# A change to a kernel

A Trainium2 kernel in Tile. Each change is traced through the code before it is run; then its result is given, and at the end why.

## The inputs

From the reference program:

~~~python
D_MODEL = 1024
BATCH = 1
SEQ = 128
DEPTH = 1
DEC_BATCH = 1
DEC_SEQ = 512
PAST_LEN = 128
GRID_W = 64
EPS = 1e-6
CONV_W = 3
N_BRANCH = 4
D_A = 256
H_B = 4
DK_B = 64
DV_B = 64
DQK_B = H_B * DK_B
D_B = H_B * DV_B
HGRN_CHUNK = 32
H_C = 4
HD_C = 64
D_C = H_C * HD_C
NA_ROWS = 8
NA_COLS = 16
NA_QCB = NA_COLS
NA_KCB = 2 * NA_COLS
G_D = 4
D_D = 256
CHUNK_D = 128
D_FF = 2816
IN_SIZES = (D_A, D_A, D_A, DQK_B, DQK_B, DQK_B, D_B, D_B, D_C, D_C, D_C, D_D, D_D)
W_IN = sum(IN_SIZES)
IN_SPLITS = tuple(int(s) for s in np.cumsum(IN_SIZES)[:-1])
kernel_name = 'hybrid_gated_mixers_diffusion_step'
_drawn_inputs = setup_inputs
def setup_inputs(seed: int = 0) -> dict:
    key = jax.random.key(seed)
    ks = jax.random.split(key, 32)
    f32 = jnp.float32
    D = D_MODEL
    def nrm(i, shape, scale):
        return jax.random.normal(ks[i], shape, f32) * scale
    return {
        'x_prompt': nrm(0, (BATCH, SEQ, D), 1.0),
        'x_sample': nrm(1, (DEC_BATCH, DEC_SEQ, D), 1.0),
        'cache_k': nrm(2, (DEC_BATCH, DEPTH, H_C, PAST_LEN, HD_C), 1.0),
        'cache_v': nrm(3, (DEC_BATCH, DEPTH, H_C, PAST_LEN, HD_C), 1.0),
        'state_hgrn': nrm(4, (DEC_BATCH, DEPTH, 2, H_B, DK_B, DV_B), 0.5),
        'c': nrm(5, (DEC_BATCH, D), 1.0),
        'c_ctx': nrm(6, (D,), 1.0),
        'norm1_g': 1.0 + nrm(7, (DEPTH, D), 0.05),
        'norm2_g': 1.0 + nrm(8, (DEPTH, D), 0.05),
        'w_ada': nrm(9, (DEPTH, D, 6 * D), 0.5 * D ** -0.5),
        'b_ada': nrm(10, (DEPTH, 6 * D), 0.01),
        'w_in': nrm(11, (DEPTH, D, W_IN), D ** -0.5),
        'conv_a_w': nrm(12, (DEPTH, CONV_W, D_A), CONV_W ** -0.5),
        'conv_a_b': nrm(13, (DEPTH, D_A), 0.01),
        'hgrn_lb': nrm(14, (DEPTH, 2, DQK_B), 0.5),
        'hgrn_norm_g': 1.0 + nrm(15, (DEPTH, D_B), 0.05),
        'na_rpb': nrm(16, (DEPTH, H_C, 2 * NA_ROWS - 1, 2 * NA_COLS - 1), 0.1),
        'gmlp_norm_g': 1.0 + nrm(17, (DEPTH, D_D), 0.05),
        'gmlp_ws': nrm(18, (DEPTH, G_D, CHUNK_D, CHUNK_D), CHUNK_D ** -0.5),
        'gmlp_b': 1.0 + nrm(19, (DEPTH, G_D, CHUNK_D), 0.05),
        'w_br_a': nrm(20, (DEPTH, D_A, D), D_A ** -0.5),
        'w_br_b': nrm(21, (DEPTH, D_B, D), D_B ** -0.5),
        'w_br_c': nrm(22, (DEPTH, D_C, D), D_C ** -0.5),
        'w_br_d': nrm(23, (DEPTH, D_D, D), D_D ** -0.5),
        'w_gate': nrm(24, (DEPTH, D, N_BRANCH * D), D ** -0.5),
        'b_gate': nrm(25, (DEPTH, N_BRANCH * D), 0.01),
        'w_o': nrm(26, (DEPTH, D, D), D ** -0.5),
        'w_up': nrm(27, (DEPTH, D, 2 * D_FF), D ** -0.5),
        'ffn_conv_w': nrm(28, (DEPTH, CONV_W, 2 * D_FF), CONV_W ** -0.5),
        'ffn_conv_b': nrm(29, (DEPTH, 2 * D_FF), 0.01),
        'w_down': nrm(30, (DEPTH, D_FF, D), D_FF ** -0.5),
        'final_norm_g': 1.0 + nrm(31, (D,), 0.05),
    }
def setup_inputs(seed=0):
    import zlib
    import numpy as np
    out = dict(_drawn_inputs(seed))
    spreads = {}
    factors = {'cache_k': 5.01,
     'cache_v': 4.28,
     'state_hgrn': 8.0,
     'norm2_g': 3.999,
     'b_ada': 3.288,
     'conv_a_b': 47.643,
     'hgrn_norm_g': 8.0,
     'na_rpb': 64.0,
     'gmlp_norm_g': 6.602,
     'gmlp_b': 6.509,
     'b_gate': 8.0,
     'ffn_conv_b': 8.0}
    for name, (base, spread) in spreads.items():
        noise = np.random.default_rng([zlib.crc32(name.encode()), seed]).standard_normal(out[name].shape)
        drawn = base * np.exp(spread * noise) if base else spread * noise
        out[name] = __import__('jax').numpy.asarray(drawn.astype(out[name].dtype))
    for name, factor in factors.items():
        out[name] = (out[name] * factor).astype(out[name].dtype)
    return out
~~~

## The kernel

This version passes the check below. Parts that the changes do not touch are left out, as marked.

~~~python
from contextlib import ExitStack
import numpy as np
import concourse.bass as bass
import concourse.tile as tile
from concourse import mybir
from concourse._compat import with_exitstack
F32 = mybir.dt.float32
F32R = mybir.dt.float32r
U8 = mybir.dt.uint8
AF = mybir.ActivationFunctionType
ALU = mybir.AluOpType
AX = mybir.AxisListType
P = 128
HD = [4, 5, 2.1, 7, 2.2, 1.4, 1.5, 5, 2.0, 2, 11]
NPAIR = 22
# ... lines 16 to 23 left out
wh1b AT3 wh2b wl1b Q20 A4 rd3 wl2b P21 m13 ad4 m03 P22 xa3 AT4 A5 xb3 ha3 rd4 hb3 P30 m14 ad5 m04
Q11 lo3 xa4 AT5 Q12 P31 rd5 xb4 ha4 A6 m15 m05 hb4 xa5 lo4 P40 ad6 P32 xb5 ha5 A7 hb5 lo5 Q21 Q22
ad7 AT6 AT7 rd6 P41 rd7 m16 P42 m17 m06 m07 xa6 Q30 Q31 Q32 xa7 ha6 P50 P51 xb6 ha7 xb7 hb6 P52 hb7
# ... lines 27 to 32 stand in the diff
D = 1024
EPS = 1e-6
DFF = 2816
# ... lines 36 to 44 left out
def tile_step(ctx: ExitStack, tc: tile.TileContext, a: dict, outs: list, dbg=None):
    nc = tc.nc
    *o_y, o_ck, o_cv, o_st = outs
    PSUM = bass.MemoryType.PSUM
    const = ctx.enter_context(tc.tile_pool(name="const", bufs=1))
    big = ctx.enter_context(tc.tile_pool(name="big", bufs=1))
    wp = ctx.enter_context(tc.tile_pool(name="wp", bufs=3))
    rp = ctx.enter_context(tc.tile_pool(name="rp", bufs=3))
    gp = ctx.enter_context(tc.tile_pool(name="gp", bufs=4))
    dram = ctx.enter_context(tc.tile_pool(name="dram", bufs=1, space=bass.MemoryType.DRAM))
# ... lines 55 to 62 left out
    def step(j):
        try:
            j[0] = now[0] + (next(j[1]) or 0.0) * j[2]
# ... lines 66 to 76 left out
    def start(gen, delay=0.0, slack=1.0):
        jobs.append([now[0] + delay, gen, slack])
# ... lines 79 to 87 left out
    def nm(s):
        cnt[0] += 1
        return f"{s}_{cnt[0]}"
    def region(tag, shape, dt=F32):
        return big.tile(shape, dt, tag=tag, name=nm(tag))
    def pm():
        return psm.tile([P, 512], F32, tag="m", name=nm("m"))
# ... lines 95 to 106 left out
    ten, vec, pool, act, mm = nc.tensor, nc.vector, nc.gpsimd, nc.scalar.activation, nc.tensor.matmul
    ovec, opool, oact = Ordered(nc.vector), Ordered(nc.gpsimd), Ordered(nc.scalar).activation
    def dump(name, ap):
        if dbg is not None and name in dbg:
# ... lines 111 to 114 left out
    ones = const.tile([P, 32], F32, name="ones")
# ... lines 116 to 122 left out
    neghalf = const.tile([P, 20], F32, name="neghalf")
# ... lines 124 to 143 left out
    def modulate(f, x, eng=vec):
# ... lines 145 to 150 left out
    def ada_cols(fs, tag, homes, gap):
# ... lines 152 to 166 left out
        for f in fs:
            load(f + (1 if tag is not None else 2))
            raw = raws.pop(f)
            junk = gp.tile([P, D], mybir.dt.bfloat16, tag="gt", name=nm("junk"))
# ... lines 171 to 202 left out
    def feat(src, kt=8):
        raw = rp.tile([P, kt, P], F32, tag="raw", name=nm("raw"))
# ... lines 205 to 217 left out
    def rows(src, nk, nc_, tag=None, dma=False):
        raw = rp.tile([P, nk, nc_], F32, tag="raw", name=nm("raw"))
# ... lines 220 to 235 left out
    def gemm_half(o, c, w, k0, ks, kt, rh, rl, ticks=True):
# ... lines 237 to 251 left out
    R = {}
# ... lines 253 to 256 left out
    def evac_in(sec, n, ps):
# ... lines 258 to 283 left out
        elif sec in ("ac", "ax", "ab"):
# ... lines 285 to 298 left out
        elif sec in ("ck", "cq", "cv"):
            if sec == "cv":
                dst = need("G", "CG", [P, 1280])[:, n * T:(n + 1) * T]
            else:
                f = need("F", "CF", [P, 2560])
                o = 0 if sec == "ck" else 1280
                dst = f[:, o + n * T:o + (n + 1) * T]
# ... lines 306 to 308 left out
            for (b, r0, r1) in ((0, 0, 5), (1, 5, 8)):
                src = ps[:, b, 0:(r1 - r0) * 64].rearrange("p (r g c) -> p r g c", g=cg, c=cw)
                act(dv[:, r0:r1], src, AF.Copy, scale=sc)
            act(dst[:, TS:T], ps[:, 1, 192:320], AF.Copy, scale=sc)
    def hgrn():
# ... lines 314 to 316 left out
        at = region("MG0", [P, 2, 10, P])
# ... lines 318 to 356 left out
        for l in range(7):
# ... lines 358 to 365 left out
            W = 64 if l == 6 else 32
            ns = 320 // W
            for s0, par in ([(s_, r) for s_ in range(0, 10, ns) for r in range(2)] if l else ()):
                b = slice(64 * par, 64 * par + 64)
                m = pm()
                for i in range(s0, s0 + ns):
                    for g in range(P // W):
                        d, t0 = (0, W * g) if l < 5 else (1 - g % 2, W * (g ^ 1))
                        t0 += (i % 5) * P
                        k0 = i * P + W * g
# ... lines 376 to 503 left out
    def gmlp():
        du = R["DX0"][:, 0:1280]
        x1 = R["DX1"]
        vg, yt = x1[:, 0:1280], x1[:, 1280:2560]
# ... lines 508 to 547 left out
    def attn():
# ... lines 549 to 638 left out
        def s1(u):
            pr, n, _ = units_[u]
# ... lines 641 to 677 left out
        def s3(u):
            pr, n, _ = units_[u]
# ... lines 680 to 725 left out
    def tok_tile(sec, kh, w):
        if kh == 0:
            g0, g1 = pg(), pg()
            R[sec + "_ps"] = [g0[:, 0, :], g0[:, 1, :], g1[:, 0, :], g1[:, 1, :], pm()]
            if sec == "i":
                dst = need("E", "HE", [P, 2560])[:, 1280:2560]
            else:
                dst = region("X1", [P, 2560])
                R["DX1"] = dst
            R[sec + "_dst"] = dst
        dst = R[sec + "_dst"]
        for t in range(5):
            o = R[sec + "_ps"][t][:, 0:256]
            for k in range(4):
                ts = slice(t * P, (t + 1) * P)
                kx = kh * 4 + k
                for i, (x, h) in enumerate(((xhk, 0), (xlk, 0), (xhk, 1))):
                    mm(o, x(kx)[:, ts], w[:, h, k, :], start=(kx == 0 and i == 0), stop=(kx == 7 and i == 2))
                tick(0.33)
            if kh == 1:
                v = dst[:, t * 256:(t + 1) * 256]
                act(v, o, AF.Copy)
                if sec == "dv":
                    act(dst[:, 1280 + t * 256:1280 + (t + 1) * 256], v, AF.Square,
# ... lines 750 to 761 left out
    hdr = dram.tile([2, P, 4, T], F32, name="hdr")
# ... lines 763 to 766 left out
    ycd = dram.tile([P, 2, 2, T], F32, name="ycd")
    merged = []
    MHT = ["C", "A", "B", "D"]
    mh = {}
    def gate_tile(bi, n, w):
# ... lines 772 to 776 left out
        gt = gp.tile([P, T], F32, tag="gt", name=nm("gt"))
        gc = C_BG + GI[br] * 8 + n
        act(c2(gt), ps[:, :, 0:HC], AF.Sigmoid, bias=p1[:, gc:gc + 1])
        if n == 0:
# ... lines 781 to 786 stand in the diff
        pb = pg()
        gemm(pb, w, 8, 2, lambda k: y[:, 0, k, :], lambda k: y[:, 1, k, :])
        mg = merged[n // 4][:, n % 4, :]
        pbv = pb[:, :, 0:HC]
        if bi == 0:
            vec.tensor_tensor(c2(mg), pbv, c2(gt), ALU.mult)
        else:
            vec.tensor_tensor(c2(gt), pbv, c2(gt), ALU.mult)
            vec.tensor_tensor(mg, mg, gt, ALU.add)
    for bi in range(4):
        for n in range(8):
# ... lines 798 to 800 left out
            def ld_(bi=bi, n=n, br=br):
                return feat(a["w_gate"][GI[br] * 8 + n], 10)
            def cp(w, bi=bi, n=n):
# ... lines 804 to 809 stand in the diff
        nc.sync.dma_start(ycd, R["yc"].bitcast(F32))
        f = [region(t, [P, 2, 4, HC]) for t in "CB"]
        for c in range(2):
            for h in range(2):
                nc.sync.dma_start(f[c][:, h], hdr[h][:, :, c * HC:(c + 1) * HC])
# ... lines 815 to 820 stand in the diff
        for i, h, c in ((1, 0, 0), (2, 1, 0), (4, 1, 1), (3, 0, 1)):
            cs = slice(c * HC, (c + 1) * HC)
            gx["x"][i] = xh[:, 4 * h:4 * h + 4, cs], xl[h][:, :, cs]
        gx["t3"] = a12
        vec.tensor_tensor(a22, a21, a22, ALU.subtract)
        yield 1.5
        vec.tensor_tensor(a21, a11, a21, ALU.subtract)
        yield 1.5
        vec.tensor_tensor(a11, a22, a11, ALU.subtract)
        yield 1.5
        vec.tensor_tensor(a12, a12, a11, ALU.add)
        yield 1.5
        for i, x in ((6, a11), (5, a22), (7, a21)):
# ... lines 834 to 836 left out
    def g_split(i, x):
        h, l = gx["x"][i]
        act(h, x, AF.Copy)
        vec.tensor_tensor(l, x, h.bitcast(F32), ALU.subtract)
    def gp_id(p_):
        return PAIRS[p_]
    def gp_load(p_):
        bi, n = gp_id(p_)
        r = [rp.tile([P, 10, P], F32, tag="raw", name=nm("raw"))]
        r.append(region("G", [P, 10, P]) if p_ % 2 == 0 else rp.tile([P, 10, P], F32, tag="raw", name=nm("raw")))
# ... lines 847 to 849 left out
    def gunit(p_, i):
        if p_ % 2 == 0:
            return wp.tile([P, 5, 4, P], F32R, tag="w", name=nm("w"))
# ... lines 853 to 855 left out
    def low(w, x, h):
        ovec.tensor_tensor(w, x, h.bitcast(F32), ALU.subtract)
# ... lines 858 to 913 left out
    def g_merge(p_, i, pb):
        bi, n = gp_id(p_)
        n += 4 * i
        gt = gw[p_, "gt", i]
# ... lines 918 to 923 left out
        oact(o, x, AF.Sigmoid, bias=p1[:, gc:gc + 1])
# ... lines 925 to 929 left out
            ga = gw[p_, "gt", 0] = gp.tile([P, T], F32, tag="gt", name=nm("ga"))
            gb = gw[p_, "gt", 1] = gp.tile([P, T], F32, tag="gt", name=nm("gb"))
# ... lines 932 to 979 left out
        for p_ in range(GPAIR + 1):
# ... lines 981 to 996 left out
    x2t = []
    wo = {}
    st2 = const.tile([P, 4, 4], F32, name="st2")
    axs = [None]
    x2d = dram.tile([2, P, 4, T], F32, name="x2d")
# ... lines 1002 to 1005 left out
    def x2s(n, c):
        return x2t[n // 4][:, n % 4, c * HC:(c + 1) * HC]
    def add_out(ps, n, c, g, eng=None):
        x = x2s(n, c)
        for (t0, t1, v) in pieces(c):
            (eng or vec).scalar_tensor_tensor(x[:, t0:t1], ps[:, t0:t1], gcol[:, g, v, n % 8:n % 8 + 1], x[:, t0:t1],
                                              ALU.mult, ALU.add)
    def square(n, c, first, later=None):
        ax = axs[0]
        if first:
            oact(ax[:, c], x2s(n, c), AF.Square, scale=1.0 / 32)
            return
        q = gp.tile([P, HC], F32, tag="gt", name=nm("q"))
        oact(q, x2s(n, c), AF.Square, scale=1.0 / 32)
        add = lambda: ovec.tensor_tensor(ax[:, c], ax[:, c], q, ALU.add)
        if later is None:
            add()
        else:
            later.append(add)
    def stats_a(c, m):
        for j, t in enumerate((0, P, HC - P)):
            mm(m[:, 2 * j:2 * j + 2], axs[0][:, c, t:t + P], ones[:, 0:2], start=True, stop=True)
        pe(0.5)
    def stats_s(c, m):
        s = st2[:, c, 0:3]
        ovec.tensor_scalar(s, m[:, 0:6].rearrange("p (j v) -> p j v", v=2)[:, :, 0], EPS, None, ALU.add)
        opool.tensor_tensor(s, s, neghalf[:, 0:3], ALU.pow)
        return s
    def stats_d(c):
        dg = gp.tile([P, 3, P], F32, tag="gt", name=nm("dg"))
        ovec.tensor_tensor(dg, ident.unsqueeze(1).to_broadcast([P, 3, P]),
                           st2[:, c, 0:3].unsqueeze(2).to_broadcast([P, 3, P]), ALU.mult)
        return dg
# ... lines 1039 to 1041 left out
    def stats_c(dg, m):
        for j, (t, w) in enumerate(((0, P), (P, P), (2 * P, HC - 2 * P))):
            mm(m[:, t:t + w], onesf, dg[:, j, P - w:P], start=True, stop=True)
        pe(0.6)
# ... lines 1046 to 1067 left out
    def wo_mm(o, w, c, ks, first, last):
        for k in ks:
            for i, (hw, hx) in enumerate(((0, 0), (0, 1), (1, 0))):
                mm(o, w[:, hw, k, :], mh[k // 2][:, hx, k % 2, c * HC:(c + 1) * HC],
                   start=(first and k == ks[0] and i == 0), stop=(last and k == ks[-1] and i == 2))
            tick(0.44)
    def wo_end(o, n, c):
        add_out(o, n, c, 0)
        square(n, c, n == 0)
# ... lines 1077 to 1080 left out
    def wo_tile(n, w):
        if n == 0:
            start(up_early(), UE[2])
            axs[0] = region("G", [P, 2, HC])
            x2t.extend([region("E", [P, 4, T]), region("X0", [P, 4, T])])
            for i in range(2):
                pool.dma_start(x2t[i], a["x_t"][:, 4 * i:4 * i + 4])
# ... lines 1088 to 1101 left out
        if n == HOLD - 1:
# ... lines 1103 to 1106 left out
            nc.sync.dma_start(x2d[0], x2t[0])
# ... lines 1108 to 1111 left out
        nc.sync.dma_start(x2d[1][:, :, 0:HC], x2t[1][:, :, 0:HC])
        xw = hh["w"] = region("XH", [P, 4, 4, HC], F32R)
        sm, rb = pm(), pm()
        o = pm()[:, 0:HC]
        wo_mm(o, wo[5], 1, KO[0], True, False)
        stats_a(0, sm)
        dg = stats_b(0, sm)
# ... lines 1119 to 1123 left out
        stats_c(dg, rb)
        for q in range(2):
            normed(0, q, rb)
# ... lines 1127 to 1130 left out
        scaled(6, 1)
        wo_full(7, 1, w)
        scaled(7, 1)
# ... lines 1134 to 1140 stand in the diff
        r = []
        for h in range(2):
            if h == 1 and p_ % 2 == 1 and p_ > 1:
                r.append(region("G", [P, 2, 4, P]))
            else:
                r.append(rp.tile([P, 2, 4, P], F32, tag="raw", name=nm("raw")))
            nc.sync.dma_start(r[h], a["w_up"][p_, h])
        return r
    def unit(p_, i):
        tag = None if p_ % 2 else ("MG1" if p_ == 0 else "MG0", "E", "C")[i]
        if tag is None:
            return wp.tile([P, 5, 4, P], F32R, tag="w", name=nm("w"))
        return region(tag, [P, 5, 4, P], F32R)
    def up_ah(p_, raw):
        w = up[p_, "A"] = unit(p_, 0)
        oact(w[:, 0:2], raw, AF.Copy)
    def low_dma(w, x):
        oact(w, x, AF.Copy, scale=-1.0)
        opool.dma_start(w, x, accum_op=ALU.add)
    def up_al(p_, raw):
        w = up[p_, "A"]
        ovec.tensor_tensor(w[:, 2:4], raw, w[:, 0:2].bitcast(F32), ALU.subtract)
# ... lines 1163 to 1166 left out
    upd = dram.tile([4, P, 5, 4, P], F32, name="upd")
    def up_early():
# ... lines 1169 to 1171 left out
        rb = region("H", [P, 8, P])
        for r, p_, h in ((r2, 2, 0), (r3, 3, 0), (ra, 0, 0), (rb, 0, 1), (r1, 1, 0)):
# ... lines 1174 to 1181 left out
        for p_, r, tag in ((0, ra, "MG1"), (1, r1, "S0")):
            w = up[p_, "A"] = region(tag, [P, 4, 4, P], F32R)
# ... lines 1184 to 1186 left out
        b11, b21, b22, b12 = ra[:, 0:4], ra[:, 4:8], rb[:, 0:4], rb[:, 4:8]
# ... lines 1188 to 1198 left out
        for i, v in enumerate((q[3], b22)):
# ... lines 1200 to 1203 left out
        up[p_, u] = w
# ... lines 1205 to 1230 left out
    def prod(o, p_, i, first, part=None):
# ... lines 1232 to 1240 left out
        for k in range(4) if part is None else ():
            for j, (w, x) in enumerate(((wh, xh_), (wh, xl_), (wl, xh_))):
                mm(o, w[:, k, :], x[:, k, :], start=(first and k == 0 and j == 0),
                   stop=(k == 3 and j == 2), skip_group_check=True)
            tick(0.44)
    def up_start(p_):
        if p_ == 2 or p_ == 3:
            up[p_, "b"] = [pm()[:, 0:HC], None]
        else:
            g = pg()
            up[p_, "b"] = [g[:, 0, 0:HC], g[:, 1, 0:HC]]
        if p_ >= BRIDGE:
            prod(up[p_, "b"][0], p_, 1, True)
            first_copy(p_)
        b3 = up[p_, "b3"] = pm()[:, 0:HC]
        if p_ >= BRIDGE:
            prod(b3, p_, 2, True)
        else:
            for part in range(2):
                prod(up[p_, "b"][0], p_, 1, True, part)
# ... lines 1261 to 1265 left out
    def first_copy(p_):
        s1 = up[p_, "s1"] = gp.tile([P, HC], F32, tag="gt", name=nm("s1"))
        oact(s1, up[p_, "b"][0], AF.Copy)
    def first_sum(p_):
        ovec.tensor_tensor(ubuf(p_, 0)[:, 1:1 + HC], up[p_, "b3"], up[p_, "s1"], ALU.add)
    UW = 642
    def ubuf(p_, i):
        key = ("MG1", "X0")[i] + "u"
        if key not in fx:
            fx[key] = region(key[:-1], [P, 2560])
            for j in range(4):
                z = fx[key][:, UW * j:UW * j + 1]
                opool.memset(z, 0.0)
                if j < 3:
                    opool.memset(fx[key][:, UW * j + TS + 1:UW * j + TS + 2], 0.0)
# ... lines 1281 to 1292 left out
    def centre(p_, i):
        n = p_ + 22 * i
        z = up[p_, "z", i] = xz()[:, 641 * (zc[0] % 3):641 * (zc[0] % 3) + 641]
        zc[0] += 1
        oact(z, ubuf(p_, i)[:, 1:642], AF.Identity, scale=p2[:, 44 + n:45 + n], bias=p2[:, 132 + n:133 + n])
    def taps(p_, i):
        n = p_ + 22 * i
        u, z = ubuf(p_, i), up[p_, "z", i]
        ovec.scalar_tensor_tensor(z, u[:, 0:641], p2[:, n:n + 1], z, ALU.mult, ALU.add)
        ovec.scalar_tensor_tensor(z, u[:, 2:643], p2[:, 88 + n:89 + n], z, ALU.mult, ALU.add)
    def gate(p_):
        oact(up[p_, "z", 1], up[p_, "z", 1], AF.Silu)
    def gated(p_):
# ... lines 1306 to 1312 stand in the diff
            up[p_, "b"][1] = pm()[:, 0:HC]
        b1 = up[p_, "b"][0]
        prod(b1, p_, 6, False)
        oact(tmp(p_ % 2), b1, AF.Copy)
    def up_pair(p_, r):
        n, q, o = p_ + 1, p_ - 1, p_ - 2
        inner, nx = p_ < NPAIR, n < NPAIR
        if p_ == 0:
            prod(up[p_, "b"][1], p_, 5, True)
# ... lines 1322 to 1325 left out
        if q >= 0:
            oact(tmp(2), up[q, "b"][0], AF.Copy)
            for (i0, i1, c) in S2:
                ovec.tensor_tensor(ubuf(q, 1)[:, c:c + i1 - i0], up[q, "b"][1][:, i0:i1], tmp(2)[:, i0:i1],
                                  ALU.subtract)
# ... lines 1331 to 1346 left out
        if inner:
            if p_ + 2 < NPAIR:
                r[p_ + 2] = up_load(p_ + 2)
            elif p_ + 2 == NPAIR:
# ... lines 1351 to 1354 left out
        if q >= 0:
            c1 = up[q, "b"][0]
# ... lines 1357 to 1366 left out
        if q >= 0:
            prod(up[q, "b"][1], q, 3, False)
            ovec.tensor_tensor(ubuf(q, 1)[:, 1:1 + HC], up[q, "b"][1], tmp(q % 2), ALU.subtract)
# ... lines 1370 to 1386 left out
    def operands():
        t = region("X0", [P, 2, 4, HC])
        t5, t6 = t[:, 0], t[:, 1]
        a11, a12, a21, a22 = [hh[c][:, q] for c in range(2) for q in range(2)]
        x4, x6, x5, x7 = [region(t_, [P, 2, 4, HC], F32R) for t_ in ("XL0", "A", "B", "D")]
        fx["x"].update({i: (x[:, 0], x[:, 1]) for i, x in ((6, x6), (5, x5), (7, x7), (4, x4))})
        def lo(x, v):
            ovec.tensor_tensor(x[:, 1], v, x[:, 0].bitcast(F32), ALU.subtract)
        ovec.tensor_tensor(t5, a21, a22, ALU.subtract)
        oact(x5[:, 0], t5, AF.Copy)
        ovec.tensor_tensor(t6, t5, a11, ALU.subtract)
        oact(x6[:, 0], t6, AF.Copy)
        lo(x5, t5)
        ovec.tensor_tensor(a21, a11, a21, ALU.subtract)
        oact(x7[:, 0], a21, AF.Copy)
        lo(x6, t6)
        oact(x4[:, 0], a22, AF.Copy)
        lo(x7, a21)
        ovec.tensor_tensor(t5, a12, t6, ALU.add)
        lo(x4, a22)
# ... lines 1407 to 1410 left out
    def up_all(_):
# ... lines 1412 to 1420 left out
        for p_ in range(2):
            up[p_, "b"] = [g[p_][:, c, 0:HC] for c in range(2)]
        dg = None
        for p_ in range(BRIDGE):
            if p_ > 1:
                up[p_, "b"] = [pm()[:, 0:HC], None]
            b3 = up[p_, "b3"] = pm()[:, 0:HC]
            prod(up[p_, "b"][0], p_, 1, True)
            if p_ < BRIDGE - 1:
                first_copy(p_)
            if p_ == 0:
                stats_a(1, g[0][:, 1])
                dg = stats_b(1, g[0][:, 1])
            if p_ == 1:
                stats_c(dg, g[1][:, 1])
# ... lines 1436 to 1445 left out
        for p_ in range(NPAIR + 1):
            up_pair(p_, r)
        taps(NPAIR - 1, 1)
        gate(NPAIR - 1)
        gated(NPAIR - 1)
        keep(NPAIR - 1)
        fixed[0] = False
# ... lines 1453 to 1465 stand in the diff
        i = 12 * o + k
        tag = RG[i // 8]
        if tag not in dn:
            dn[tag] = region(tag, [P, 8, HC])
        return dn[tag][:, i % 8:i % 8 + n]
# ... lines 1471 to 1481 stand in the diff
            k1 = min(11, k + 8 - (12 * o + k) % 8)
            back(o, h, c, k, k1, eng)
            k = k1
    def chain(g):
        tag, n, at = (("S0", 4, 2 * g), ("S0", 4, 2 * g), ("H", 2, 0), ("F", 5, 0), ("F", 5, 2), ("F", 5, 4))[g]
# ... lines 1487 to 1502 stand in the diff
            dn["r" + tag] = region(tag, [P, 4 if tag == "XH" else 2, 2, 2, HC], F32R)
        return dn["r" + tag][:, j]
# ... lines 1505 to 1535 stand in the diff
            low_dma(flat2(s[:, 1, 0:n]), flat2(x))
        else:
            ovec.tensor_tensor(s[:, 1, 0:n], x, s[:, 0, 0:n].bitcast(F32), ALU.subtract)
    def down_start(part_):
        if part_ == 0:
            for i in range(3):
                load_group(i)
        else:
            backs(0, 0, 0)
            for i in range(3, 6):
                load_group(i)
            backs(1, 0, 1)
            prep_w(0)
            prep_x(0)
    def group_mm(o, i, js):
        p_, g = GR[i]
        w, s = slots["w", i], slots["x", i]
        for kk in range(many(g)):
            k = 2 * g + kk
# ... lines 1555 to 1586 stand in the diff
    def down_all(_):
        x2t[:] = [region("X0", [P, 4, T]), region("X1", [P, 4, T])]
        backs(2, 1, 1)
        axs[0] = region("G", [P, 2, HC])
        g1 = [pm(), pm(), pm(), pm()]
        gg = [pg(), pg()]
        g2 = [gg[j // 2][:, j % 2] for j in range(4)]
# ... lines 1594 to 1668 stand in the diff
    UP = len(units) - 2
    def ahead(i):
        for j in range(i, min(i + DMA_AHEAD + 1, len(units))):
# ... lines 1672 to 1683 left out
    pool.memset(nap, float(np.e))
    oten, osp = Ordered(nc.tensor), Ordered(nc.sync)
    fs = {}
    def half(i, p_):
        return fs["raw", i][:, 4 * p_:4 * p_ + 4], fs["w", i][:, :, 4 * p_:4 * p_ + 4]
    def load(x):
# ... lines 1690 to 1692 left out
        elif x[0] in "pc":
            osp.dma_start(*((p1, a["p1"]) if x == "p" else (cst, a["cst"])))
        elif x[0] == "a":
            fs["ada", i] = region(("A", "B", "C", "D", "E", "S0", "A", "B")[i], [P, 8, 256])
            osp.dma_start(fs["ada", i], a["w_ada"][i])
        else:
            if x[2] == "a":
                fs["raw", i] = rp.tile([P, 8, P], F32, tag="raw", name=nm("raw"))
                fs["w", i] = wp.tile([P, 2, 8, P], F32R, tag="w", name=nm("w"))
            p_ = "ab".index(x[2])
            osp.dma_start(half(i, p_)[0], a["w_in"][OFF[SECTIONS[i // 2]] // P + i % 2][:, 4 * p_:4 * p_ + 4])
    def norm_op(x, i):
        m = st1[:, i:i + 1]
        if x == "sq":
            junk = gp.tile([P, D], mybir.dt.bfloat16, tag="gt", name=nm("junk"))
            oact(junk, xt[i], AF.Square, scale=1.0 / 32, accum_out=m)
        elif x == "pw":
            opool.tensor_scalar(m, m, EPS, None, ALU.add)
            opool.tensor_tensor(m, m, neghalf[:, 0:1], ALU.pow)
        else:
            ovec.tensor_scalar(xt[i], xt[i], m, 0.0, ALU.mult, ALU.add)
    def turn_op(x, i, h):
# ... lines 1715 to 1721 left out
        else:
            dst, src = xT[h][:, :, i * P:(i + 1) * P], m.rearrange("p (k c) -> p k c", k=4)
            if h == 0:
                oact(dst, src, AF.Copy)
            else:
                ovec.tensor_copy(dst, src)
    def weight_op(x, i, p_):
        raw, w = half(i, p_)
# ... lines 1730 to 1765 left out
    def product_op(x, k, i):
        if "o" not in fs:
            g0, g1, m0, m1 = pg(), pg(), pm(), pm()
# ... lines 1769 to 1776 left out
    def bound_op(i):
        c = p1[:, C_LB:C_LB + 4]
        if i == 0:
            ovec.tensor_tensor(lbx, c, c, ALU.subtract)
        elif i == 1:
            opool.tensor_tensor(lbe, nap, lbx, ALU.pow)
        elif i == 2:
            ovec.reciprocal(lb, lbe)
            ovec.tensor_tensor(lbe, lbe, lb, ALU.mult)
            ovec.tensor_tensor(lb, lbe, lbe, ALU.subtract)
# ... lines 1787 to 1792 left out
    for x in FIRST.split():
# ... lines 1794 to 1797 left out
        elif x == "ba":
            ovec.tensor_scalar(bada1, p1[:, C_BADA:C_BADA + 48], 1.0, None, ALU.add)
        elif x[:2] in ("sq", "pw", "sc"):
            norm_op(x[:2], n[0])
        elif x[:2] == "ev" or x[0] == "T":
            turn_op(*(("ev", *n) if x[0] == "e" else ("T", int(x[1]), int(x[2]))))
        elif x[0] == "w":
            weight_op(x[:2], *n)
        elif x[:2] in ("ad", "AT", "rd", "m0", "m1"):
            ada_op(x[:2], n[0])
        elif x[0] == "A":
            ada_op("A", int(x[1]))
        elif x[:2] == "lb":
            bound_op(n[0])
        elif x[0] in "PQ":
# ... lines 1813 to 1818 left out
    p2 = const.tile([P, 184], F32, name="p2t")
    nc.sync.dma_start(p2, a["p2"])
# ... lines 1821 to 1835 left out
        if i < 1:
            rd[4 + i] = units[4 + i][1](ld[4 + i])
    for i in range(3, len(units)):
# ... lines 1839 to 1845 stand in the diff
    arr = {}
    for k in ["x_prompt", "x_sample", "cache_v", "state_hgrn", "b_ada", "gmlp_b"]:
        arr[k] = f(k)
    def tiles(w, k, c):
        return np.ascontiguousarray(w.reshape(k, P, -1, c).transpose(2, 1, 0, 3))
    w_in = f("w_in")[0]
    arr["w_in"] = tiles(w_in, 8, P)
    arr["w_tok"] = np.stack([tiles(w_in[:, OFF[s]:OFF[s] + 256], 8, 256)[0].reshape(P, 2, 4, 256)
                             .transpose(1, 0, 2, 3) for s in ("i", "dv")])
    br = np.concatenate([f("w_br_" + b)[0] for b in "abcd"], 1)
    arr["w_gate"] = tiles(np.concatenate([f("w_gate")[0], br], 0), 10, P)
    w = arr["w_gate"].reshape(4, 2, 4, P, 10, P)
    arr["w_gp"] = np.ascontiguousarray(
        np.stack([w[:, 0], w[:, 1][..., [4, 5, 6, 7, 0, 1, 2, 3, 8, 9], :]], 2)).reshape(16, 2, P, 10, P)
    w = tiles(f("w_up")[0], 8, P).reshape(2, NFF, P, 2, 4, P)
    arr["w_up"] = np.ascontiguousarray(np.stack([w[0], w[1, :, :, ::-1]], 1))
    w = f("w_ada")[0]
    arr["w_ada"] = tiles(np.concatenate([w[:, :D].reshape(D, 8, 1, P), w[:, D:2 * D].reshape(D, 8, 1, P)], 2)
                         .reshape(D, 2 * D), 8, 256)
    arr["w_adt"] = np.ascontiguousarray(w[:, 2 * D:].T.reshape(32, P, D))
    arr["cc"] = np.concatenate([f(k).reshape(1, -1) for k in ("c", "c_ctx")], 0)
    arr["w_o"] = tiles(f("w_o")[0], 8, P)
    arr["w_down"] = np.ascontiguousarray(f("w_down")[0].reshape(2, 11, P, 2, 512).transpose(0, 3, 2, 1, 4))
    x = np.concatenate([f("x_sample")[0], f("x_prompt")[0]], 0)
    arr["x_t"] = np.ascontiguousarray(x.T.reshape(8, P, T).transpose(1, 0, 2))
    rows = [f(k).reshape(-1, P) for k in ["c", "c_ctx", "b_ada", "norm1_g", "norm2_g", "conv_a_w",
                                          "conv_a_b", "hgrn_lb", "hgrn_norm_g", "gmlp_norm_g", "b_gate"]]
    arr["p1"] = np.ascontiguousarray(np.concatenate(rows, 0).T)
    rows = [f(k).reshape(-1, P) for k in ("ffn_conv_w", "ffn_conv_b", "final_norm_g")]
    arr["p2"] = np.ascontiguousarray(np.concatenate(rows, 0).T)
    arr["gmlp_ws"] = np.ascontiguousarray(f("gmlp_ws")[0].transpose(2, 0, 1).reshape(P, 512))
    arr["cache_k"] = np.ascontiguousarray(f("cache_k")[0, 0].reshape(2, 2, P, 64).transpose(1, 3, 0, 2)
                                          .reshape(P, 256))
    rpb = f("na_rpb")[0]
    pad = np.zeros((4, 15, 64), rpb.dtype)
    pad[:, :, 16:47] = rpb
    r, c = np.arange(8), np.arange(16)
    mgi, ji, ci = np.arange(6), np.arange(8), np.arange(8)
# ... lines 1884 to 1886 left out
    row, col = np.broadcast_arrays(row, col)
    arr["rpbe"] = np.ascontiguousarray(pad[:, row, col].reshape(4, P, 384))
    amask = np.zeros((P, 3, 4, 8, 8), np.float32)
# ... lines 1890 to 1895 left out
    arr["amask"] = amask.reshape(P, 768)
    s, t = np.arange(P)[:, None] % 32, np.arange(32)[None, :]
    lm = np.zeros((P, 5, 32), np.float32)
# ... lines 1899 to 1902 left out
    arr["cst"] = np.concatenate([np.eye(P), s == t], 1).astype(np.float32)
    return arr
def build(arrays, dbg_shapes=None):
    import concourse.bacc as _bacc
    nc = _bacc.Bacc("TRN2", target_bir_lowering=False, num_devices=1, dynamic_dma_scratch_size=4096)
    args = {k: nc.dram_tensor(f"in_{k}_dram", v.shape, mybir.dt.from_np(v.dtype), kind="ExternalInput").ap()
            for k, v in arrays.items()}
    outs = [nc.dram_tensor(f"out_{i}_dram", s, mybir.dt.from_np(np.dtype(d)), kind="ExternalOutput").ap()
            for i, (s, d) in enumerate(_OUTS)]
# ... lines 1912 to 1916 left out
    return nc
def kernel(**inputs):
    from concourse.bass_utils import run_bass_kernel_spmd as _run
# ... lines 1920 to 1925 stand in the diff
~~~

## The check

Each version is built for the chip and then run in the instruction-level simulator with its race detector on. The run must end, and the outputs must be finite and agree with the reference within bounds. A version can fail by a data race, a semaphore race, a deadlock, NaN or inf, wrong values, a read of memory that it has not written, or a refusal by the build. The simulator fills memory that was never written with NaN and refuses most reads of bytes that still belong to an earlier tile. Tile gives a tile its slot at its first write; tiles of one tag take their slots in the order in which the code first writes them, while other ready work may be reordered; a deadlock over slots is found when the kernel is built. The race detector takes semaphore waits and drains, with what follows from them, as order. Queue order serves between TensorE's matmuls and transposes, except in the row-tile case below; on another engine it does not order a compute instruction's write after an earlier compute instruction's read, whatever the distance. It also counts as data races, when nothing orders them, two engines on one PSUM bank and 32-partition quadrant, reads included; two matmuls from different row tiles of one tiling mode into one bank and quadrant; and two Pool instructions in which different Q7 cores both read or both write the same 16 partitions, the cores being counted from each operand's start partition. A wait on an engine's compute instruction covers its earlier compute instructions. Most reads of SBUF or PSUM bytes last written under another tensor's name are refused, padding included.

## Change 1, to the kernel above

~~~diff
--- before.py
+++ after.py
@@ -27,6 +27,7 @@
 Q40 lo6 Q41 P60 lo7 P61 Q60 Q42 Q50 P62 P70 Q51 Q70 P71 Q52 Q61 Q71 P72 Q62 Q72
 """
 UE = [3, 2.4, 6]
+WS = 7
 T = 640
 TS = 512
 HC = 320
@@ -781,6 +782,7 @@
             drain(lambda: "y" + br in R and "hgrn_done" in R)
         if (bi, n) == (0, 4):
             drain(lambda: "ada47" in R)
+            start(weight_sums(), 10)
         if bi == 0 and n % 4 == 0:
             merged.append(region("MG%d" % (n // 4), [P, 4, T]))
         y = R["y" + br]
@@ -804,6 +806,19 @@
                 gate_tile(bi, n, w)
             plain(ld_, cp)
     gx, gw = {}, {}
+    wsum = dram.tile([4, P, 11, 512], F32, name="wsum")
+    def weight_sums():
+        for k0, k1 in ((0, 4), (4, 8), (8, 11)):
+            for dst, src, acc in ((0, (0, 0), 0), (3, (0, 1), 0), (0, (0, 1), 1), (3, (1, 1), 1), (1, 0, 0),
+                                  (1, (1, 1), 1), (2, 1, 0), (2, (1, 0), 1)):
+                x = wsum[src] if isinstance(src, int) else a["w_down"][src[0], src[1]]
+                o, x = [v[:, k0:k1].rearrange("p a b -> p (a b)") for v in (wsum[dst], x)]
+                if acc:
+                    pool.dma_start(o, x, accum_op=ALU.add)
+                else:
+                    pool.dma_start(o, x)
+                yield WS
+        R["wsum"] = True
     def g_operands():
         while "yc" not in R:
             yield 1
@@ -815,6 +830,7 @@
         yield 8
         while "ada47" not in R:
             yield 1
+        yield 10
         (a11, a12), (a21, a22) = [[x[:, h] for h in range(2)] for x in f]
         ops = {i: region(t, [P, 2, 4, HC], F32R) for i, t in ((6, "X0"), (5, "X1"), (7, "F"))}
         gx["x"] = {i: (x[:, 0], x[:, 1]) for i, x in ops.items()}
@@ -1134,7 +1150,7 @@
         nc.sync.dma_start(x2d[1][:, :, HC:T], x2t[1][:, :, HC:T])
     for n in range(8):
         plain(lambda n=n: feat(a["w_o"][n]), lambda w, n=n: wo_tile(n, w))
-    actd = dram.tile([NPAIR, P, T + 1], F32, name="actd")
+    actd = dram.tile([NPAIR, P, T], F32, name="actd")
     fx = {}
     up = {}
     def up_load(p_):
@@ -1306,7 +1322,8 @@
         za, zg = up[p_, "z", 0], up[p_, "z", 1]
         ovec.tensor_tensor(zg, zg, za, ALU.mult)
     def keep(p_):
-        opool.dma_start(actd[p_], up[p_, "z", 1])
+        opool.dma_start(actd[p_][:, 0:TS], up[p_, "z", 1][:, 0:TS])
+        opool.dma_start(actd[p_][:, TS:T], up[p_, "z", 1][:, TS + 1:T + 1])
     S2 = ((0, 192, 321), (192, HC, 514))
     def up_u2(p_):
         if up[p_, "b"][1] is None:
@@ -1453,13 +1470,13 @@
     units.append((lambda: None, lambda pr: None, up_all))
     dn, slots = {}, {}
     RG = ["E", "C", "MG0", "A", "B", "D"]
-    ORDER = (1, 5, 6, 4, 7, 2, 3)
-    CHAIN = {1: (0, 1), 5: (1, 1), 6: (1, 0)}
+    ORDER = (1, 5, 6, 3, 7, 2, 4)
+    BLOCK = {1: (0, 0), 2: (1, 0), 3: (1, 1)}
+    WSUM = {5: 0, 6: 1, 4: 2, 7: 3}
+    STARTS = (1, 5, 2)
     GR = [(p_, g) for p_ in ORDER for g in range(6)]
-    FIRST_BANKS = (1, 6, 7, 3)
-    X_DMA = [(p_, g) for p_, gs in ((5, range(2, 6)), (6, (1, 3, 5)), (7, (1, 3)), (2, range(6)), (3, range(6)))
-             for g in gs]
-    chained = []
+    FIRST_BANKS = (1, 6, 7, 4)
+    X_DMA = [(p_, g) for p_, gs in ((5, range(2, 6)), (6, (1, 3, 5)), (3, (1, 3, 5))) for g in gs]
     def many(g):
         return 1 if g == 5 else 2
     def atile(o, k, n):
@@ -1471,11 +1488,7 @@
     def back(o, h, c, k0, k1, eng):
         dst = atile(o, k0, k1 - k0)
         src = actd[11 * h + k0:11 * h + k1].rearrange("n p t -> p n t")
-        if c == 0:
-            eng.dma_start(dst, src[:, :, 0:HC])
-        else:
-            eng.dma_start(dst[:, :, 0:TS - HC], src[:, :, HC:TS])
-            eng.dma_start(dst[:, :, TS - HC:HC], src[:, :, TS + 1:T + 1])
+        eng.dma_start(dst, src[:, :, c * HC:(c + 1) * HC])
     def backs(o, h, c, eng=nc.sync):
         k = 0
         while k < 11:
@@ -1487,16 +1500,13 @@
         if "w" + tag not in dn:
             dn["w" + tag] = region(tag, [P, n, 512])
         return dn["w" + tag][:, at:at + many(g)]
-    def wblock(b, g):
-        return a["w_down"][b[0], b[1]][:, 2 * g:2 * g + many(g)]
+    def wblock(p_, g):
+        w = a["w_down"][BLOCK[p_][0], BLOCK[p_][1]] if p_ in BLOCK else wsum[WSUM[p_]]
+        return w[:, 2 * g:2 * g + many(g)]
     flat2 = lambda x: x.rearrange("p a b -> p (a b)")
     def load_group(i):
         p_, g = GR[i]
-        if p_ == 1:
-            nc.sync.dma_start(chain(g), wblock((0, 0), g))
-        elif p_ in (2, 3):
-            r = slots["raw", i] = rp.tile([P, 2, 512], F32, tag="raw", name=nm("raw"))[:, 0:many(g)]
-            nc.sync.dma_start(r, wblock((1, 0) if p_ == 2 else (1, 1), g))
+        nc.sync.dma_start(chain(g), wblock(p_, g))
     def ring(i):
         tag, j = (("XH", i % 8), ("XL%d" % (i % 8 // 2 - 2), i % 2))[i % 8 > 3]
         if "r" + tag not in dn:
@@ -1505,31 +1515,25 @@
     def prep_w(i):
         p_, g = GR[i]
         n = many(g)
-        wr = slots.pop(("raw", i)) if p_ in (2, 3) else chain(g)
         w = slots["w", i] = wp.tile([P, 2, 2, 512], F32R, tag="w", name=nm("w"))
-        oact(w[:, 0, 0:n], wr, AF.Copy)
-        ovec.tensor_tensor(w[:, 1, 0:n], wr, w[:, 0, 0:n].bitcast(F32), ALU.subtract)
-        if p_ in CHAIN:
-            opool.dma_start(flat2(wr), flat2(wblock(CHAIN[p_], g)), accum_op=ALU.add)
-        elif p_ == 4:
-            nc.sync.dma_start(wr, wblock((0, 1), g))
-            chained.append(lambda: opool.dma_start(flat2(wr), flat2(wblock((1, 1), g)), accum_op=ALU.add))
+        oact(w[:, 0, 0:n], chain(g), AF.Copy)
+        ovec.tensor_tensor(w[:, 1, 0:n], chain(g), w[:, 0, 0:n].bitcast(F32), ALU.subtract)
+        if i + 6 < len(GR):
+            load_group(i + 6)
     def prep_x(i):
         p_, g = GR[i]
         n, k = many(g), 2 * g
         a11, a21, a22, a12 = [atile(o, k, n) for o in range(4)] if p_ != 1 else [atile(0, k, n)] * 4
-        x = {1: a11, 4: a22, 7: a21, 2: a12, 3: a12}.get(p_)
+        x = {1: a11, 6: a22, 7: a21, 2: a12, 4: a11}.get(p_)
         if x is None:
             x = gp.tile([P, 2, HC], F32, tag="gt", name=nm("x"))[:, 0:n]
         if p_ == 5:
             ovec.tensor_tensor(x, a21, a22, ALU.subtract)
             ovec.tensor_tensor(a21, a11, a21, ALU.subtract)
         elif p_ == 6:
-            ovec.scalar_tensor_tensor(x, a21, -1.0, a22, ALU.mult, ALU.subtract)
-        elif p_ == 7:
-            ovec.tensor_tensor(a22, a22, a21, ALU.add)
+            ovec.scalar_tensor_tensor(a22, a21, -1.0, a22, ALU.mult, ALU.subtract)
         elif p_ == 3:
-            ovec.tensor_tensor(a12, a12, a22, ALU.subtract)
+            ovec.tensor_tensor(x, a12, a22, ALU.add)
         s = slots["x", i] = ring(i)
         oact(s[:, 0, 0:n], x, AF.Copy)
         if GR[i] in X_DMA:
@@ -1555,32 +1559,31 @@
             for j in js:
                 for q, (h, x) in enumerate(((0, 0), (0, 1), (1, 0))):
                     mm(o[j], w[:, h, kk, j * P:(j + 1) * P], s[:, x, kk, :],
-                       start=(p_ in (1, 5, 4, 2, 3) and k == 0 and q == 0), stop=(k == 10 and q == 2),
+                       start=(p_ in STARTS and k == 0 and q == 0), stop=(k == 10 and q == 2),
                        skip_group_check=True)
                 tick(0.44)
-    ENDS = {1: ((0, 0, 1),), 5: ((4, 0, 1), (4, 1, 1)), 6: ((4, 0, 2),), 4: ((0, 1, 1),),
-            7: ((4, 1, 2), (0, 1, 1)), 2: ((0, 0, 1),), 3: ((4, 0, 1),)}
+    ENDS = {1: (0, 0, 1), 5: (4, 1, 1), 6: (4, 0, 2), 3: (4, 0, 1), 7: (4, 1, 2), 2: (0, 0, 1), 4: (0, 1, 1)}
     def ended(p_, j, o):
-        for n, c, g in ENDS[p_]:
-            add_out(o[j], j + n, c, g)
-            if p_ in (7, 2, 3):
-                square(j + n, c, (p_, n, j) in ((7, 4, 0), (2, 0, 0)), adds)
+        n, c, g = ENDS[p_]
+        add_out(o[j], j + n, c, g)
+        if p_ in (3, 7, 2):
+            square(j + n, c, j == 0 and p_ != 2, adds)
     adds = []
     def add_up():
         while adds:
             adds.pop(0)()
     def down_end_f(rb):
         for n in range(8):
-            x = x2s(n, 1)
+            x = x2s(n, 0)
             ovec.scalar_tensor_tensor(x, x, p2[:, 176 + n:177 + n], rb[:, 0:HC], ALU.mult, ALU.mult)
             if n % 2 == 1:
-                nc.sync.dma_start(o_y[1][:, n - 1:n + 1], x2t[n // 4][:, n % 4 - 1:n % 4 + 1, HC:T])
+                nc.sync.dma_start(o_y[0][:, n - 1:n + 1], x2t[n // 4][:, n % 4 - 1:n % 4 + 1, 0:HC])
             yield
     def gained(n, to=None):
-        ovec.tensor_scalar(x2s(n, 0) if to is None else to, x2s(n, 0), p2[:, 176 + n:177 + n], None, ALU.mult)
+        oact(x2s(n, 1) if to is None else to, x2s(n, 1), AF.Copy, scale=p2[:, 176 + n:177 + n])
     TP = ((0, P), (P, P), (2 * P, HC - 2 * P))
     def turned(n, banks, x=None):
-        x = x2s(n, 0) if x is None else x
+        x = x2s(n, 1) if x is None else x
         for (t, w), m in zip(TP, banks):
             ten.transpose(m[0:w, n % 4 * P:(n % 4 + 1) * P], x[:, t:t + w], ident)
         pe(0.33)
@@ -1594,75 +1597,79 @@
         fixed[0] = True
         late, tail, px = [], [], 3
         for i, (p_, g) in enumerate(GR):
-            if 5 < i + 4 < len(GR):
-                load_group(i + 4)
-            if i in (4, 9):
-                opool.dma_start(x2t[i // 9], x2d[i // 9])
-            if i == 12:
-                backs(3, 1, 0, opool)
             if 0 < i < len(GR) - 2:
                 prep_w(i + 2)
+            if i in (3, 6):
+                nc.sync.dma_start(x2t[i // 6], x2d[i // 6])
+            if i == 8:
+                backs(3, 1, 0)
+            if i == 24:
+                backs(0, 1, 1)
             for _ in range(2):
                 if px <= min(i + (2 if i < 3 else 3 if i < 6 else 4), len(GR) - 1):
                     prep_x(px)
                     px += 1
-            if chained and GR[i + 1][1] != 0:
-                chained.pop(0)()
             o = [m[:, 0:HC] for m in (g1 if p_ in FIRST_BANKS else g2)]
             if i >= len(GR) - 2:
                 continue
             group_mm(o, i, range(4))
             add_up()
-            for _ in range(2 if p_ == 2 and g == 1 else 1):
+            for _ in range(2 if p_ == 4 and g == 1 else 1):
                 if late and (p_ != 5 or g > 1):
                     late.pop(0)()
-            for _ in range(2):
+            for _ in range(4):
                 next(tail[0], None) if tail else None
             if g == 5:
                 late += [lambda p_=p_, j=j, o=o: ended(p_, j, o) for j in range(4)]
-            if p_ == 2 and g == 3:
-                stats_a(1, g1[0])
-                stats_s(1, g1[0])
-            if p_ == 2 and g == 4:
-                dg = stats_d(1)
-            if p_ == 2 and g == 5:
-                stats_c(dg, g1[1])
-                rb = gp.tile([P, HC], F32, tag="gt", name=nm("rb"))
-                oact(rb, g1[1][:, 0:HC], AF.Copy)
-                tail.append(down_end_f(rb))
-            if p_ == 3 and g == 3:
-                for n in range(4):
+            if p_ == 4 and g == 1:
+                for n in range(4, 8):
                     gained(n)
-        for _ in tail[0]:
-            pass
+            if p_ == 4 and g == 2:
+                add_up()
+                stats_a(0, g2[0])
+                stats_s(0, g2[0])
+            if p_ == 4 and g == 3:
+                stats_c(stats_d(0), g2[1])
+                tail.append(down_end_f(g2[1]))
         for j in range(4):
+            if j == 3:
+                for n in range(4, 7):
+                    turned(n, [g2[0], g2[2], g2[3]])
             for i in range(len(GR) - 2, len(GR)):
                 group_mm(o, i, (j,))
+            if j < 2:
+                for _ in range(2):
+                    next(tail[0], None)
+            add_out(o[j], j, 1, 1)
             add_up()
-            add_out(o[j], j + 4, 0, 1)
+            q = gp.tile([P, HC], F32, tag="gt", name=nm("q"))
+            oact(q, x2s(j, 1), AF.Square, scale=1.0 / 32)
             if j < 3:
-                square(j + 4, 0, False, adds)
-                gained(j + 4)
-            else:
-                q = gp.tile([P, HC], F32, tag="gt", name=nm("q"))
-                oact(q, x2s(7, 0), AF.Square, scale=1.0 / 32)
+                adds.append(lambda q=q: ovec.tensor_tensor(axs[0][:, 1], axs[0][:, 1], q, ALU.add))
+                gained(j)
+        turned(7, [g2[0], g2[2], g2[3]])
+        for n in range(3):
+            turned(n, g1)
+        m = g2[1]
+        for k, x in enumerate((axs[0][:, 1], q)):
+            if k:
                 last = gp.tile([P, HC], F32, tag="gt", name=nm("last"))
-                gained(7, last)
-                for n in range(4):
-                    turned(n, g2)
-                for n in range(4, 7):
-                    turned(n, g1)
-        m = g2[3]
+                gained(3, last)
+            for j, (t, w) in enumerate(TP):
+                c = 6 * k + 2 * j
+                mm(m[0:w, c:c + 2], x[:, t:t + w], ones[:, 0:2], start=True, stop=True)
+        turned(3, g1, last)
+        s = st2[:, 1, 0:3]
+        v = m[:, 0:12].rearrange("p (k j v) -> p k j v", k=2, j=3)[:, :, :, 0]
+        ovec.tensor_scalar(st2[:, 2, 0:3], v[:, 0], EPS, None, ALU.add)
+        ovec.tensor_tensor(s, v[:, 1], st2[:, 2, 0:3], ALU.add)
+        opool.tensor_tensor(s, s, neghalf[:, 0:3], ALU.pow)
         for j, (t, w) in enumerate(TP):
-            for k, x in enumerate((axs[0][:, 0], q)):
-                mm(m[0:w, 2 * j:2 * j + 2], x[:, t:t + w], ones[:, 0:2], start=(k == 0), stop=(k == 1))
-        turned(7, g1, last)
-        s = stats_s(0, m)
-        for j, (t, w) in enumerate(TP):
-            oact(x2t[0][0:w, j, 0:512], g2[j][0:w, :], AF.Copy, scale=s[0:w, j:j + 1])
-            ovec.tensor_scalar(x2t[1][0:w, j, 0:512], g1[j][0:w, :], s[0:w, j:j + 1], None, ALU.mult)
-            for h in range(2):
-                nc.sync.dma_start(o_y[0][t:t + w, h * 512:(h + 1) * 512], x2t[h][0:w, j, 0:512])
+            y = x2t[0][:].rearrange("p a b -> p (a b)")[:, j * D:(j + 1) * D] if j < 2 else \
+                x2t[1][:].rearrange("p a b -> p (a b)")[:, 0:D]
+            oact(y[0:w, 0:512], g1[j][0:w, :], AF.Copy, scale=s[0:w, j:j + 1])
+            ovec.tensor_scalar(y[0:w, 512:D], (g2[0], g2[2], g2[3])[j][0:w, :], s[0:w, j:j + 1], None, ALU.mult)
+            nc.sync.dma_start(o_y[1][t:t + w], y[0:w])
         fixed[0] = False
     units.append((lambda: None, lambda pr: None, down_all))
     DMA_AHEAD, PREP_AHEAD = 4, 2
@@ -1839,7 +1846,7 @@
         ahead(i)
         units[i][2](rd[i])
         rd[i] = ld[i] = None
-_OUTS = [((320, 1024), "float32"), ((128, 8, 320), "float32"), ((1, 1, 4, 128, 64), "float32"),
+_OUTS = [((128, 8, 320), "float32"), ((320, 1024), "float32"), ((1, 1, 4, 128, 64), "float32"),
          ((1, 1, 4, 128, 64), "float32"), ((1, 1, 2, 4, 64, 64), "float32")]
 def host_arrays(inputs):
     f = lambda k: np.ascontiguousarray(inputs[k])
@@ -1920,6 +1927,6 @@
     arrays = host_arrays(inputs)
     nc = build(arrays)
     r = _run(nc, [{f"in_{k}_dram": v for k, v in arrays.items()}], core_ids=[0]).results[0]
-    y, yt, *rest = [r[f"out_{i}_dram"] for i in range(len(_OUTS))]
-    y = np.concatenate([y, yt.transpose(2, 1, 0).reshape(HC, D)], 0)
+    yt, y, *rest = [r[f"out_{i}_dram"] for i in range(len(_OUTS))]
+    y = np.concatenate([yt.transpose(2, 1, 0).reshape(HC, D), y], 0)
     return (np.ascontiguousarray(y[TS:])[None], np.ascontiguousarray(y[:TS])[None], *rest)
~~~

### Trace

1. The hunks, in order.
 - `WS = 7`: a pacing constant.
 - `gate_tile`: at (0, 4) it starts `weight_sums()`.
 - New DRAM tile `wsum` [4, P, 11, 512], filled by Pool DMAs, some accumulating.
 - `g_operands`: an extra `yield 10`.
 - `actd` loses its pad column, and `keep` becomes two DMAs.
 - Tables: `ORDER`, `BLOCK`, `WSUM`, `STARTS`, `FIRST_BANKS`, `X_DMA`.
 - `back`: one DMA per chunk. `load_group`: always into `chain(g)`.
 - `prep_w`: reloads six groups ahead. `prep_x`: new operands.
 - `group_mm`, `ENDS`, `ended`: new start flags and targets.
 - `down_end_f` now handles token half 0; `gained` and `turned` handle half 1.
 - `down_all`: new reload points and a new tail; the statistics use g2[0] and g2[1].
 - `_OUTS` and the host code swap the two y outputs.

2. Are the weight sums right? The trips per k range give wsum0 = W00, wsum3 = W01, wsum0 += W01, wsum3 += W11, wsum1 = wsum0, wsum1 += W11, wsum2 = wsum1, wsum2 += W10. The results are W00+W01, W00+W01+W11, all four, and W01+W11. The source `0` passes `isinstance(src, int)`. Rows are 4*512 = 2048 elements for the first two k ranges and 3*512 = 1536 for the last, which stays within the CCE limit of 2048 that the Trainium skill's DMA page gives. These DMAs are on Pool, as accumulation requires. Each accumulate must wait for the earlier write of the same bytes; they are accesses of one tracked tile, so Tile generates that wait.

3. Is `wsum` written before it is read? The job makes 24 yields of 7 units, about 168 plus the delay of 10. No line drains on `R["wsum"]`. The first reader is `load_group(6)`, called by `prep_w(0)` in `down_start(1)`. One full `prod` ticks 4*0.44 = 1.76, and up to that point there are many pairs of seven products, with the gate and output phases before them. The scheduler of jobs is left out in part, but the printed ticks exceed 178 by a wide margin. No fault is visible.

4. `actd`. `z` is 641 wide with the pad at column 512. `keep` copies 0:512 to 0:512 and 513:641 to 512:640, both 128 wide in the second piece. `back` reads `c * HC:(c + 1) * HC`, so [0, 320) and [320, 640). The shapes agree, and the pad is never carried.

5. Algebra, with A11, A21, A22, A12 in atile 0 to 3 and Wij the weight blocks counted from 1.
 - p1: M1 = A11·W11, into g1, start.
 - p5: M5 = (A21-A22)(W11+W12), into g2, start; a21 becomes A11-A21.
 - p6: a22 = -(A11-A21)-A22 = A21-A11-A22, times W11+W12+W22, onto g1.
 - p3: (A12+A21-A11-A22)·W22, onto g2. `ENDS` gives C12 = M5+M3-M1-M6 = A11·W12+A12·W22, right.
 - p7: (A11-A21)(W12+W22), onto g1. C22 = M5-M1-M6-M7 = A21·W12+A22·W22, right.
 - p2: A12·W21, into g2, start. C11 = M1+M2, right.
 - p4: atile 0 times all four, onto g1. `backs(0, 1, 1)` at i = 24 puts A22 there, after p5's last read of A11 and before p4's first `prep_x` at i = 32. C21 = A21·W11+A22·W21, right.
 
 The start flags in `STARTS` cover the first use of g1 and both fresh uses of g2.

6. Weight slots. `prep_w(i)` reads `chain(g)` twice and then calls `load_group(i + 6)`, whose g is the same. The last trip, `prep_w(35)`, loads group 41, and `prep_w(41)` runs at i = 39. The raw ring is no longer needed. `ring` still has eight entries for at most four groups ahead.

7. x2 loads at i = 3 and 6 precede their first `add_out`. p1's ends are appended at i = 5 and popped from i = 8, since p5 needs g > 1; p5's ends on x2t[1] pop from i = 12. This closes in trace order.

8. Sums of squares. p3 with j = 0 writes `ax[:, 0]` first, p7 with j = 0 writes `ax[:, 1]` first, and p2 adds to half 0. p2's ends are appended at i = 35 and popped 1, 2, 1 at i = 36, 37, 38. At i = 38 `add_up()` runs before `stats_a(0, g2[0])`, so half 0 is complete and g2[0] has been evacuated. `gained` for n = 4 to 7 at i = 37 follows p7's squares at i = 30 to 33.

9. Does the half-0 output finish? `down_end_f` makes eight trips, n = 0 to 7, with one `yield` each, and stores at n = 1, 3, 5, 7:
 `nc.sync.dma_start(o_y[0][:, n - 1:n + 1], ...)`.
 GR has 42 entries and p4 holds i = 36 to 41, so `tail.append(down_end_f(g2[1]))` at g == 3 is i = 39. Inside trip 39, `for _ in range(4): next(tail[0], None) if tail else None` stands above the append, so `tail` is still empty there. Trips 40 and 41 meet `if i >= len(GR) - 2: continue` before that loop. The main loop therefore advances the generator zero times.

10. The other advances are in the last loop: `if j < 2: for _ in range(2): next(tail[0], None)`. That makes j = 0 two and j = 1 two, four in total, running n = 0, 1, 2, 3 and storing columns 0:2 and 2:4. The removed lines `for _ in tail[0]: pass` would have exhausted the generator. No later printed line of `down_all` touches `tail`, which is local to it. n = 4 to 7 are never scaled and never stored.

11. Could another line write `o_y[0][:, 4:8]`? The final DMAs go to `o_y[1][t:t + w]`. `_OUTS[0]` is (128, 8, 320), and the host transposes all eight blocks into the first 320 tokens. Half of the features, 512 to 1023, of those tokens come from output memory never written, which holds the NaN fill.

12. The rest of the tail. Transposes for n = 4 to 6 go to g2[0], g2[2], g2[3], and `m = g2[1]` is reused after its `rb` reads. Rows 64:128 of m, columns 4:6 and 10:12, still hold the full-height `stats_c` result of the same tile, so they are defined. Each Vector operation has one PSUM input. y for j < 2 lies in x2t[0] columns 0:2048 of 2560, and for j = 2 in x2t[1]. The tail of half 1 is consistent: g1 gives columns 0:512 and g2 gives 512:1024.

13. Weighing. The algebra, the reload order and the slots hold. The unfinished generator is certain on every schedule: four of eight trips are emitted. The build has nothing to object to, and no instruction reads the unwritten output bytes, so the run should end with NaN in the first y output. If the output buffer were prefilled with finite data, the same fault would show as wrong values; the stated NaN fill makes non-finite output the forecast.

Verdict before the run: it produces NaN or inf (chance of passing: 4 in 100).

### Result

The version produced NaN or inf.

~~~text
output 0 (1, 128, 1024): relative error 1.696e-06 (under 2e-2 is asked for); farthest at (0, 32, 561): 0.27047300338745117 for 0.2704537510871887
output 1 (1, 512, 1024): relative error nan (under 2e-2 is asked for); farthest at (0, 0, 512): nan for 0.16892758011817932; 163840 of 524288 elements are not finite
output 2 (1, 1, 4, 128, 64): relative error 5.508e-07 (under 2e-2 is asked for); farthest at (0, 0, 0, 18, 53): 3.2967779636383057 for 3.296774387359619
output 3 (1, 1, 4, 128, 64): relative error 5.511e-07 (under 2e-2 is asked for); farthest at (0, 0, 1, 19, 24): -2.5397555828094482 for -2.5397591590881348
output 4 (1, 1, 2, 4, 64, 64): relative error 9.212e-07 (under 2e-2 is asked for); farthest at (0, 0, 1, 3, 18, 30): -1.6173521280288696 for -1.617345929145813
~~~

## Trying a fix

Steps 9 to 11 found this fault. The 163840 non-finite elements in output 1 equal 320 tokens times 512 features, the unstored columns 4 to 7 of `o_y[0]`; the first named position, (0, 0, 512), opens them. The repair must supply the four missing trips before `m = g2[1]` is rewritten.

~~~diff
--- before.py
+++ after.py
@@ -1638,7 +1638,6 @@
             for i in range(len(GR) - 2, len(GR)):
                 group_mm(o, i, (j,))
-            if j < 2:
-                for _ in range(2):
-                    next(tail[0], None)
+            for _ in range(2):
+                next(tail[0], None)
             add_out(o[j], j, 1, 1)
             add_up()
~~~

Two advances on each of four trips make eight, so n = 0 to 7 are scaled and all four stores are emitted. The last read of `rb`, which is g2[1], precedes the statistics matmuls into it, and the stores precede the reuse of both x2t tiles. The generator allocates no tile, so slots stay as they were. The added Vector reads shift the timing a little; a hidden race is the remaining, small risk. Chance of passing: 93 in 100.

The patched version passed the check.

The run confirms that the eight advances complete both outputs within bounds, with no race or deadlock reported; the patched version was not run on a chip. The patch cures the fault. It gives up no part of the change. In the code, the scaling of n = 4 and 5 stands before the products of j = 3, and that of n = 6 and 7 stands after them, before the statistics matmuls into g2[1]. Moving the `tail.append` block above the `next` loop in trip 39 is another place to mend.

## Why change 1 failed

The deciding rule comes from the code: a generator emits only what `next` reaches, and each of its stores stands in a trip that some call must start. The simulator's NaN fill makes an unreached store visible. The kernel before the change also had `for _ in tail[0]: pass`, which would run every remaining trip whatever the count; there its main loop had already made all eight advances, in trips 36 to 39. By the code, a chip would be harmed too (not run), since no instruction stores half the features of 320 tokens.

The trace in hindsight. The forecast was right, by the true cause. Steps 9 and 10 decided it, and step 11 named the features and tokens that came out bad. Step 3 rests partly on the left-out job scheduler: its "wide margin" over 178 is an estimate. The finite values of output 0, at 1.696e-06, support steps 5 to 8 and 12 for token half 1, in simulation: C21, C22, their reloads and their statistics. Output 0 holds no token of half 0, and the error of output 1 is nan, so for C11, C12 and the half-0 statistics the support is the patched version, which keeps those lines and passed. The accurate values also bear on steps 2 and 3, since they rest on sums in `wsum`. The step 2 claim that Tile orders the accumulating DMAs is supported only in simulation.

To carry over. When a change moves where a work generator is created or drops the loop that exhausts it, count the `next` calls that actually run after creation, past any `continue`, against its yields and stores.
